# A change to a kernel

A Trainium2 kernel in raw Bass. Each change is traced through the code before it is run; then its result is given, and at the end why.

## The inputs

From the reference program:

~~~python
D_MODEL = 1024
BATCH = 1
SEQ = 1024
DEPTH = 1
N_META = 16
BLK = 128
WINDOW = 128
ROPE_THETA = 10000.0
EPS = 1e-6
NEG_INF = -1e30
SWA_HQ = 8
SWA_HKV = 2
SWA_G = SWA_HQ // SWA_HKV
SWA_DH = 64
DIFF_H = 8
DIFF_DQ = 32
DIFF_DV = 2 * DIFF_DQ
IN_WIDTHS = (SWA_HQ * SWA_DH, SWA_HKV * SWA_DH, SWA_HKV * SWA_DH,
             DIFF_H * 2 * DIFF_DQ, DIFF_H * 2 * DIFF_DQ, DIFF_H * DIFF_DV)
IN_WIDTH = 2304
MIX_WIDTH = SWA_HQ * SWA_DH + DIFF_H * DIFF_DV
N_EXPERTS = 32
TOP_K = 4
D_FF = D_MODEL
SWIGLU_LIMIT = 7.0
SWIGLU_ALPHA = 1.702
MOE_BLK = 128
kernel_name = "hymba_swa_sink_diffattn_gptoss_moe"
_drawn_inputs = setup_inputs
def setup_inputs(seed: int = 0) -> dict:
    key = jax.random.key(seed)
    ks = jax.random.split(key, 24)
    f32 = jnp.float32
    def nrm(k, shape, s):
        return jax.random.normal(k, shape, f32) * s
    def gain(k, shape):
        return 1.0 + 0.05 * jax.random.normal(k, shape, f32)
    return {
        "x": nrm(ks[0], (BATCH, SEQ, D_MODEL), 1.0),
        "meta_tokens": nrm(ks[1], (N_META, D_MODEL), 1.0),
        "g_attn": gain(ks[2], (DEPTH, D_MODEL)),
        "w_in": nrm(ks[3], (DEPTH, D_MODEL, IN_WIDTH), D_MODEL ** -0.5),
        "g_q_swa": gain(ks[4], (DEPTH, SWA_DH)),
        "g_k_swa": gain(ks[5], (DEPTH, SWA_DH)),
        "g_q_diff": gain(ks[6], (DEPTH, DIFF_DQ)),
        "g_k_diff": gain(ks[7], (DEPTH, DIFF_DQ)),
        "sink_swa": nrm(ks[8], (DEPTH, SWA_HQ), 0.5),
        "lambda_q1": nrm(ks[9], (DEPTH, DIFF_DQ), 0.1),
        "lambda_k1": nrm(ks[10], (DEPTH, DIFF_DQ), 0.1),
        "lambda_q2": nrm(ks[11], (DEPTH, DIFF_DQ), 0.1),
        "lambda_k2": nrm(ks[12], (DEPTH, DIFF_DQ), 0.1),
        "g_diff_head": gain(ks[13], (DEPTH, DIFF_DV)),
        "w_out": nrm(ks[14], (DEPTH, MIX_WIDTH, D_MODEL), MIX_WIDTH ** -0.5),
        "g_ffn": gain(ks[15], (DEPTH, D_MODEL)),
        "w_router": nrm(ks[16], (DEPTH, D_MODEL, N_EXPERTS), D_MODEL ** -0.5),
        "b_router": nrm(ks[17], (DEPTH, N_EXPERTS), 0.01),
        "w_mlp1": nrm(ks[18], (DEPTH, N_EXPERTS, D_MODEL, 2 * D_FF), D_MODEL ** -0.5),
        "b_mlp1": nrm(ks[19], (DEPTH, N_EXPERTS, 2 * D_FF), 0.02),
        "w_mlp2": nrm(ks[20], (DEPTH, N_EXPERTS, D_FF, D_MODEL), D_FF ** -0.5),
        "b_mlp2": nrm(ks[21], (DEPTH, N_EXPERTS, D_MODEL), 0.02),
    }
def setup_inputs(seed=0):
    import zlib
    import numpy as np
    out = dict(_drawn_inputs(seed))
    spreads = {}
    factors = {'g_q_swa': 5.522,
     'g_k_swa': 3.717,
     'sink_swa': 8.0,
     'lambda_q2': 3.492,
     'b_mlp1': 5.73,
     'b_mlp2': 6.584}
    for name, (base, spread) in spreads.items():
        noise = np.random.default_rng([zlib.crc32(name.encode()), seed]).standard_normal(out[name].shape)
        drawn = base * np.exp(spread * noise) if base else spread * noise
        out[name] = __import__('jax').numpy.asarray(drawn.astype(out[name].dtype))
    for name, factor in factors.items():
        out[name] = (out[name] * factor).astype(out[name].dtype)
    return out
~~~

## The kernel

This version passes the check below. Parts that the changes do not touch are left out, as marked.

~~~python
import math
from contextlib import ExitStack
import numpy as np
import concourse.bass as bass
from concourse import mybir
F32 = mybir.dt.float32
F32R = mybir.dt.float32r
I32 = mybir.dt.int32
U32 = mybir.dt.uint32
ALU = mybir.AluOpType
ACT = mybir.ActivationFunctionType
AX = mybir.AxisListType
P = 128
D = 1024
KC = D // P
SEQ = 1024
NT = SEQ // P
N_META = 16
KEYS = SEQ + N_META
EPS = 1e-6
EPS_HEAD = 1e-5
HQ, HKV, DH = 8, 2, 64
G = HQ // HKV
HD, DQ, DV = 8, 32, 64
LAMBDA_INIT = 0.8 - 0.6 * math.exp(0.0)
QA, KA, VA, QD, KD, VD, IN_W = 0, 512, 640, 768, 1280, 1792, 2304
R_KA, R_QD, R_KD, R_W = 512, 640, 1152, 1664
RC = R_W // P
N_EXP, TOP_K = 32, 4
LIMIT, ALPHA = 7.0, 1.702
GLU_LIMIT = LIMIT / (1.0 + math.exp(-ALPHA * LIMIT))
CAP = SEQ
JOB = 2 * P
FEW = P // 2
MAX_JOBS = N_EXP + SEQ * TOP_K // JOB - 1
# ... lines 36 to 38 left out
    n = [0]
    def step(ins):
        n[0] += 1
        ins.then_inc(sem, 1)
        eng.wait_ge(sem, n[0])
    return step
def release(nc, semaphores):
    nc.clear_and_free_semaphores(semaphores)
    nc.all_engine_barrier()
def project(nc, a, v_all, qk_dram):
    with ExitStack() as ctx:
        sb = lambda n, s, d=F32: ctx.enter_context(nc.sbuf_tensor(n, s, d))
        used = []
# ... lines 52 to 86 stand in the diff
                                                        sem("t2_done"), sem("rotated"))
# ... lines 88 to 116 stand in the diff
        def _(sp):
            def load_x(t):
                if t >= 2:
# ... lines 120 to 387 stand in the diff
    def __init__(self, nc, ctx):
        sb = lambda n, s, d=F32: ctx.enter_context(nc.sbuf_tensor(n, s, d))
        self.nc = nc
        self.w_sb = sb("w_out_sb", [P, KC, D])
        self.wr = sb("w_router_sb", [P, KC, N_EXP])
        self.br = sb("b_router_sb", [P, N_EXP])
        self.gd = sb("g_head_sb", [P, DV])
        self.gf = sb("g_ffn_sb", [P, D])
        self.cst = sb("cst", [P, C_W])
        self.ones = sb("ones", [P, P])
        self.landed = ctx.enter_context(nc.semaphore("route_landed"))
    def load(self, sp, a):
        landed = self.landed
        sp.dma_start(self.cst[:, :], a["consts"][:, :]).then_inc(landed, 16)
        sp.dma_start(self.gd[:, :], a["g_diff_head"][0, :].partition_broadcast(P)).then_inc(landed, 16)
        for c in range(2):
            sp.dma_start(self.w_sb[:, 4 * c:4 * c + 4, :],
                         a["w_out"][0, 512 * c:512 * c + 512, :].rearrange("(k p) n -> p k n", p=P)).then_inc(landed, 16)
        sp.dma_start(self.gf[:, :], a["g_ffn"][0, :].partition_broadcast(P)).then_inc(landed, 16)
        sp.dma_start(self.br[:, :], a["b_router"][0, :].partition_broadcast(P)).then_inc(landed, 16)
        with self.nc.allow_non_contiguous_dma("128 byte rows, once"):
            sp.dma_start(self.wr[:, :, :], a["w_router"][0].rearrange("(k p) n -> p k n", p=P)).then_inc(landed, 16)
        sp.dma_start(self.ones[:, :], a["ones"][:, :]).then_inc(landed, 16)
class DiffStacks:
    def __init__(self, nc, ctx):
        sb = lambda n, s, d=F32: ctx.enter_context(nc.sbuf_tensor(n, s, d))
        sem = lambda n: ctx.enter_context(nc.semaphore(n))
        self.q_st = sb("q_st", [P, 2, 2, SEQ], F32R)
        self.k_st = sb("k_st", [P, 2, 2, KEYS], F32R)
        self.ident = sb("ident2", [P, P])
        self.lam = sb("lam", [P, 4, DQ])
        self.const_landed = sem("const_landed2")
        self.st_sem = [sem(f"stack_landed{i}") for i in range(2)]
    def load_small(self, sp, a):
        sp.dma_start(self.ident[:, :], a["consts"][:, 0:P]).then_inc(self.const_landed, 16)
        for i, n in enumerate(("lambda_q1", "lambda_k1", "lambda_q2", "lambda_k2")):
            sp.dma_start(self.lam[:, i, :], a[n][0, :].partition_broadcast(P)).then_inc(self.const_landed, 16)
    def load_head(self, sp, qk_dram, h):
        for j in range(4):
            rows = slice(32 * j, 32 * j + 32)
            for buf, at, part, n in ((self.q_st, R_QD, j % 2, SEQ), (self.k_st, R_KD, j // 2, KEYS)):
                src = qk_dram[part, at + h * 64:at + h * 64 + 64, 0:n].rearrange("(s d) n -> d s n", s=2)
                sp.dma_start(buf[rows, h % 2, :, 0:n].bitcast(F32), src).then_inc(self.st_sem[h % 2], 16)
def attend_diff(nc, a, v_all, mixed, qk_dram, stacks, weights):
    with ExitStack() as ctx:
        sb = lambda n, s, d=F32: ctx.enter_context(nc.sbuf_tensor(n, s, d))
        sem = lambda n: ctx.enter_context(nc.semaphore(n))
        ps = lambda n, s: ctx.enter_context(nc.psum_tensor(n, s, F32))
        q_st, k_st, ident, lam = stacks.q_st, stacks.k_st, stacks.ident, stacks.lam
        const_landed, st_sem = stacks.const_landed, stacks.st_sem
        e = sb("e", [P, 2, 2, KEYS])
        dsb = sb("dsb", [P, 2, KEYS])
# ... lines 440 to 442 left out
        meta_s = sb("meta_s", [P, 2, 2 * NT, N_META])
# ... lines 444 to 464 left out
        U = HD * NT
        NG = U // 4
        STEPS = U + 8
        block = ctx.enter_context(nc.Block())
        copied_in = lambda n: (n - 9) // 4 if n >= 9 and (n - 9) % 4 == 0 and (n - 9) // 4 < NG else None
        back_in = lambda n: copied_in(n - 1)
        order = [("scores", 0)]
        for n in range(STEPS):
            if 2 <= n <= U + 1:
                order.append(("meta", n - 2))
# ... lines 475 to 480 left out
        def _(sp):
# ... lines 482 to 486 left out
        def _(act):
# ... lines 488 to 495 left out
            for n in range(STEPS):
                for i in range(2):
                    if n < U:
# ... lines 499 to 503 left out
                        act.activation(e[:, n % 2, i, 0:SEQ], S(i), ACT.Exp, bias=nm[:, k:k + 1],
                                       accum_out=ls[:, n % 2, 0, i:i + 1]).then_inc(s_used, 1)
                        act.activation(e[:, n % 2, i, SEQ:KEYS], meta_s[:, (n // NT) % 2, 2 * (n % NT) + i, :], ACT.Exp,
                                       bias=nm[:, k:k + 1], accum_out=ls[:, n % 2, 1, i:i + 1]).then_inc(exp_done, 1)
# ... lines 508 to 511 left out
                if g is not None:
# ... lines 513 to 515 left out
                    act.copy(ot[:, :], o_ps[0:DV, :]).then_inc(ot_done, 1)
        @block.vector
        def _(dve):
            step = chained(dve, dve_chain)
            dve.wait_ge(const_landed, 16 * 5)
            for i in range(2):
                dve.tensor_tensor_reduce(lam[:, 2 * i, :], lam[:, 2 * i, :], lam[:, 2 * i + 1, :], 1.0, 0.0,
                                         ALU.mult, ALU.add, lw[:, i:i + 1]).then_inc(lam_dots, 1)
# ... lines 524 to 534 left out
            def maximum(n, i):
# ... lines 536 to 545 left out
                at = 2 * (n % NT) + i
# ... lines 547 to 593 left out
        def _(pool):
# ... lines 595 to 607 left out
        def _(pe):
# ... lines 609 to 679 left out
def attend_window(nc, a, v_all, mixed, qk_dram, stacks):
    with ExitStack() as ctx:
        sb = lambda n, s, d=F32: ctx.enter_context(nc.sbuf_tensor(n, s, d))
        sem = lambda n: ctx.enter_context(nc.semaphore(n))
# ... lines 684 to 692 left out
        ident = sb("ident3", [P, P])
# ... lines 694 to 696 left out
        xs = sb("xsink", [P, 2, G])
# ... lines 698 to 712 left out
        U = NT * HKV
# ... lines 714 to 716 left out
        before = [sum(nchunk[:u]) for u in range(U + 1)]
# ... lines 718 to 720 left out
        def _(sp):
            def load_piece(i):
                (q0, q1), cols = pieces[i]
                for part in range(2):
                    rows = slice(64 * part, 64 * part + 64)
                    src = qk_dram[part, 0:HQ * DH, q0:q1].rearrange("(h d) n -> d h n", d=DH)
                    sp.dma_start(q_st[rows, :, q0:q1].bitcast(F32), src).then_inc(piece_landed[i], 16)
                    for twice in range(2):
                        for k0, k1 in cols:
                            src = qk_dram[part, R_KA:R_KA + HKV * DH, k0:k1].rearrange("(h d) n -> d h n", d=DH)
                            dst = k_st[64 * twice:64 * twice + 64, part, :, k0:k1]
# ... lines 732 to 743 left out
        def _(pe):
            pe.wait_ge(landed, 16 * 3)
            def scores(u):
# ... lines 747 to 750 left out
                k0, nb = bands[t][0] * P, (nchunk[u] - 1) * P
# ... lines 752 to 869 left out
        sb = lambda n, s, d=F32: ctx.enter_context(nc.sbuf_tensor(n, s, d))
        sem = lambda n: ctx.enter_context(nc.semaphore(n))
        ps = lambda n, s: ctx.enter_context(nc.psum_tensor(n, s, F32))
        w_sb, wr, br, gd, gf = weights.w_sb, weights.wr, weights.br, weights.gd, weights.gf
        cst, ones, landed = weights.cst, weights.ones, weights.landed
        xs = sb("xs4", [P, 2, D])
        hsq = sb("hsq", [P, HD * DV])
        hs = sb("hs4", [P, HD])
        hr = sb("hr4", [P, HD])
# ... lines 879 to 882 left out
        ss = sb("ss4", [P, NT])
        rs = sb("rs4", [P, NT])
        eps = sb("eps4", [P, 2])
# ... lines 886 to 894 left out
        dst = sb("dst", [P, NT, TOP_K])
# ... lines 896 to 909 left out
        hs_done, hstd_done, head_done = sem("hs4_done"), sem("hstd4_done"), sem("head_done")
        tm_ready, mt_a, mt_v = sem("tm_ready"), sem("mt_act"), sem("mt_dve")
        o_ready, h2_done = sem("o4_ready"), sem("h2_done")
        ss_done, std_done, v_done = sem("ss4_done"), sem("std4_done"), sem("v_done")
# ... lines 914 to 923 left out
            def load_x(t):
                if t >= 2:
                    sp.wait_ge(h2_done, 2 * (t - 1))
                sp.dma_start(xs[:, t % 2, :], a["x"][0, t * P:(t + 1) * P, :]).then_inc(x_sem[t % 2], 16)
# ... lines 928 to 960 left out
            def head_std(t):
                act.wait_ge(hs_done, t + 1)
                act.activation(hr[:, :], hs[:, :], ACT.Sqrt, bias=eps[:, 1:2], scale=1.0 / DV).then_inc(hstd_done, 1)
# ... lines 964 to 1003 left out
            def heads(t):
                m = mixed[:, t, 512:1024]
                v = m.rearrange("p (h d) -> p h d", d=DV)
                step(dve.tensor_tensor(hsq[:, :], m, m, ALU.mult))
                if t >= 1:
                    dve.wait_ge(head_done, t)
                dve.tensor_reduce(hs[:, :], hsq[:, :].rearrange("p (h d) -> p h d", d=DV), AX.X, ALU.add).then_inc(hs_done, 1)
                dve.wait_ge(hstd_done, t + 1)
                step(dve.reciprocal(hr[:, :], hr[:, :]))
                step(dve.tensor_tensor(v, v, hr[:, :].unsqueeze(2).broadcast_to((P, HD, DV)), ALU.mult))
                dve.tensor_tensor(v, v, gd[:, :].unsqueeze(1).broadcast_to((P, HD, DV)), ALU.mult).then_inc(head_done, 1)
# ... lines 1015 to 1027 left out
            def normalise(t):
                dve.wait_ge(std_done, t + 1)
                step(dve.reciprocal(rs[:, t:t + 1], rs[:, t:t + 1]))
                dve.scalar_tensor_tensor(out=vs[:, t % 2, :], in0=h2[:, t % 2, :], scalar=rs[:, t:t + 1], in1=gf[:, :],
                                         op0=ALU.mult, op1=ALU.mult).then_inc(v_done, 1)
# ... lines 1033 to 1176 left out
def experts(nc, a, jobs, onehot, v_dram, slot_dram, y_dram):
    with ExitStack() as ctx:
        sb = lambda n, s, d=F32: ctx.enter_context(nc.sbuf_tensor(n, s, d))
        sem = lambda n: ctx.enter_context(nc.semaphore(n))
        ps = lambda n, s: ctx.enter_context(nc.psum_tensor(n, s, F32))
        NP = 12
        RAW, SPL, AHEAD = 6, 4, 3
        PK = KC // 2
        raw = sb("raw", [P, RAW, PK * 512])
        whi = sb("whi", [P, SPL, PK * 512], F32R)
        wlo = sb("wlo", [P, SPL, PK * 512], F32R)
# ... lines 1188 to 1194 left out
        low = sb("low_rows", [FEW, 512])
# ... lines 1196 to 1204 left out
        ident = sb("ident5", [P, P])
# ... lines 1206 to 1208 left out
        G, LIN = 0, 1
        w_landed = [sem(f"w_landed{i}") for i in range(RAW)]
        const_landed, setup = sem("const_landed5"), sem("setup5")
        hi_done, lo_done, w_used = sem("hi_split"), sem("lo_split"), sem("w_used")
# ... lines 1213 to 1584 left out
            def product(bank, xh, xl, half, kc, s, at, few, start, stop):
                hi, lo = whi[:, s, at:at + 512], wlo[:, s, at:at + 512]
                if few and half:
                    ins = pe.matmul(bank, xh[:, 1, kc, :], hi, start=start, stop=stop, skip_group_check=True)
                    ins = pe.matmul(bank[0:FEW], xh[:, 1, kc, 0:FEW], lo, start=False, stop=stop, skip_group_check=True)
                    return ins
                pe.matmul(bank, xh[:, half, kc, :], hi, start=start, stop=False, skip_group_check=True)
                pe.matmul(bank, xh[:, half, kc, :], lo, start=False, stop=False, skip_group_check=True)
                return pe.matmul(bank, xl[:, half, kc, :], hi, start=False, stop=stop, skip_group_check=True)
# ... lines 1594 to 1689 left out
        sb = lambda n, s, d=F32: ctx.enter_context(nc.sbuf_tensor(n, s, d))
        sem = lambda n: ctx.enter_context(nc.semaphore(n))
# ... lines 1692 to 1724 left out
def build(nc, a, out):
    dram = lambda n, s, d=F32: nc.dram_tensor(n, s, d, kind="Internal").ap()
    qk_dram = dram("qk_dram", [2, R_W, KEYS])
# ... lines 1728 to 1730 left out
    with nc.sbuf_tensor("gates", [P, NT, TOP_K], F32) as gates, nc.sbuf_tensor("jobs", [1, 4, NJ], I32) as jobs, \
            nc.sbuf_tensor("onehot", [P, NJ], F32) as onehot:
        with nc.sbuf_tensor("v_all", [P, NT + 1, 640], F32) as v_all:
# ... lines 1734 to 1744 left out
    cols = []
# ... lines 1746 to 1784 left out
~~~

## The check

Each version is built for the chip and then run in the instruction-level simulator with its race detector on. The run must end, and the outputs must be finite and agree with the reference within bounds. A version can fail by a data race, a semaphore race, a deadlock, NaN or inf, wrong values, a read of memory that it has not written, or a refusal by the build. The simulator fills memory that was never written with NaN and refuses most reads of bytes that still belong to an earlier tile.

## Change 1, to the kernel above

~~~diff
--- before.py
+++ after.py
@@ -52,35 +52,53 @@
         def sem(n):
             used.append(nc.alloc_semaphore(n + "_in"))
             return used[-1]
-        w_sb = sb("w_in_sb", [P, KC, IN_W])
+        T = NT + 1
+        RAW, RING, GW = 4, 14, 512
+        LATE = 2 * KC - RING
+        groups = [(VD, VD + 512, None, 0, 0), (QD, QD + 512, R_QD, DQ, 0), (KD, KD + 512, R_KD, DQ, 1),
+                  (QA, QA + 512, 0, DH, 0), (KA, KA + 256, R_KA, DH, 1)]
+        NG = len(groups)
+        rows = [P] * NT + [N_META]
+        items = [(g, t) for g in range(NG) for t in range(T) if t < NT or groups[g][0] not in (QD, QA)]
+        NI = len(items)
+        first_of = [items.index((g, 0)) for g in range(NG)]
+        last_of = [max(i for i in range(NI) if items[i][0] == g) for g in range(NG)]
+        FH = first_of[1]
+        NP = NG * KC
+        raw = sb("w_in_raw", [P, RAW, GW])
+        whi = sb("w_in_hi", [P, RING, GW], F32R)
+        wlo = sb("w_in_lo", [P, RING, GW], F32R)
         xs = sb("xs", [P, 2, D])
-        us = sb("us", [P, 2, D])
-        ut = sb("ut", [P, 2, KC, P])
+        us = sb("us", [P, D])
+        ut_hi = sb("ut_hi", [P, KC, KEYS], F32R)
+        ut_lo = sb("ut_lo", [P, KC, KEYS], F32R)
         g_sb = sb("g_attn_sb", [P, D])
         rope = sb("rope_sb", [P, NT + 1, 96])
         gains = sb("gains_sb", [P, 2, DH])
         gaind = sb("gaind_sb", [P, 2, DQ])
         ident = sb("ident1", [P, P])
-        pr = sb("pr", [P, 2, IN_W])
-        qn = sb("qn", [P, R_W])
-        t1 = sb("t1", [P, R_W])
-        t2 = sb("t2", [P, R_W])
-        ro = sb("ro", [P, 2, R_W])
-        hi = sb("qk_hi", [P, 2, RC, P], F32R)
-        lo = sb("qk_lo", [P, 2, RC, P], F32R)
-        ss = sb("ss1", [P, NT + 1])
-        rs = sb("rs1", [P, NT + 1])
-        hs = sb("hs", [P, 42])
-        hr = sb("hr", [P, 42])
+        pr = sb("pr", [P, 2, GW])
+        sq = sb("sq", [P, GW])
+        qn = sb("qn", [P, 2, GW])
+        t1 = sb("t1", [P, GW])
+        t2 = sb("t2", [P, GW])
+        ro = sb("ro", [P, 2, GW])
+        hi = sb("qk_hi", [P, 2, 4, P], F32R)
+        lo = sb("qk_lo", [P, 2, 4, P], F32R)
+        ss = sb("ss1", [P, T])
+        rs = sb("rs1", [P, T])
+        hs = sb("hs", [P, 16])
+        hr = sb("hr", [P, 16])
         eps = sb("eps1", [P, 1])
         ptu = ctx.enter_context(nc.psum_tensor("ptu", [P, 2, 512], F32))
         ptq = ctx.enter_context(nc.psum_tensor("ptq", [P, 2, 512], F32))
         pp = ctx.enter_context(nc.psum_tensor("pp", [P, 4, 512], F32))
-        w_in_sem = [sem(f"w_landed{k}") for k in range(KC)]
+        w_landed = [sem(f"w_landed{k}") for k in range(RAW)]
+        w_hi, w_lo, w_used = sem("w_hi_split"), sem("w_lo_split"), sem("w_used")
         x_sem = [sem(f"x_landed{i}") for i in range(2)]
         const_landed, consts_set = sem("const_landed"), sem("consts_set")
         ss_done, std_done, rs_done, u_done = sem("ss_done"), sem("std_done"), sem("rs_done"), sem("u_done")
-        ut_ps, ut_a, ut_v = sem("u_transposed"), sem("ut_copied_act"), sem("ut_copied_dve")
+        ut_ps, uhi_done, ulo_done = sem("u_transposed"), sem("ut_hi_done"), sem("ut_lo_done")
         proj_ps, proj_out = sem("proj_ready"), sem("proj_copied")
         sq_done, hs_done, hstd_done = sem("head_squares"), sem("head_sums"), sem("head_std")
         qn_done, gain_done, t1_done, t2_done, ro_done = (sem("qn_done"), sem("gain_done"), sem("t1_done"),
@@ -88,29 +106,18 @@
         qk_ps, hi_done, lo_done = sem("qk_transposed"), sem("hi_done"), sem("lo_done")
         qk_stored = [sem(f"qk_stored{i}") for i in range(2)]
         dve_chain = sem("dve_chain1")
-        T = NT + 1
-        rows = [P] * NT + [N_META]
-        colgroups = [[(0, 512), (512, 1024), (1024, 1536), (1536, 2048), (2048, 2304)]] * NT + \
-                    [[(512, 768), (1280, 1792), (1792, 2304)]]
-        chunks = [list(range(RC))] * NT + [[4, 9, 10, 11, 12]]
-        tgroups = [[c[i:i + 4] for i in range(0, len(c), 4)] for c in chunks]
-        ngroups_before = [sum(len(x) for x in colgroups[:t]) for t in range(T + 1)]
-        ntg_before = [sum(len(x) for x in tgroups[:t]) for t in range(T + 1)]
-        turned_after = [{}] + [{2: (0, 1), 3: (2, 3)}] * (NT - 1) + [{2: (0, 1, 2, 3)}]
-        heads_a = [(0, 10)] * NT + [(8, 10)]
-        heads_d = [(0, 32)] * NT + [(16, 32)]
-        gain_ops = [4] * NT + [2]
-        def view_a(ap, t):
-            h0, h1 = heads_a[t]
-            return ap[:, h0 * DH:h1 * DH].rearrange("p (h d) -> p h d", d=DH)
-        def view_d(ap, t, base):
-            h0, h1 = heads_d[t]
-            return ap[:, base + h0 * DQ:base + h1 * DQ].rearrange("p (h d) -> p h d", d=DQ)
-        def halves(ap, t, base):
-            r = rows[t]
-            va = view_a(ap[0:r], t).rearrange("p h (s d) -> p h s d", s=2)
-            vd = view_d(ap[0:r], t, base).rearrange("p h (s d) -> p h s d", s=2)
-            return va, vd
+        def heads(i):
+            g, t = items[i]
+            c0, c1, at, d, gain = groups[g]
+            w = 2 * DH if c0 == KA else c1 - c0
+            return rows[t], w, d, gain, (0 if d == DH else 2 * 32)
+        def split_heads(ap, d):
+            return ap.rearrange("p (h d) -> p h d", d=d)
+        def split_halves(ap, d):
+            return ap.rearrange("p (h s d) -> p h s d", s=2, d=d // 2)
+        def cols(i):
+            t = items[i][1]
+            return slice(t * P, t * P + rows[t])
         ctx.callback(release, nc, used)
         block = ctx.enter_context(nc.Block())
         @block.sync
@@ -120,268 +127,293 @@
                     sp.wait_ge(u_done, t - 1)
                 src = a["x"][0, t * P:(t + 1) * P, :] if t < NT else a["meta_tokens"][:, :]
                 sp.dma_start(xs[0:rows[t], t % 2, :], src).then_inc(x_sem[t % 2], 16)
+            def load_w(p):
+                g, k = divmod(p, KC)
+                c0, c1 = groups[g][0:2]
+                if p >= RAW:
+                    sp.wait_ge(w_lo, p - RAW + 1)
+                sp.dma_start(raw[:, p % RAW, 0:c1 - c0], a["w_in"][0, k * P:(k + 1) * P, c0:c1]
+                             ).then_inc(w_landed[p % RAW], 16)
             load_x(0)
             sp.dma_start(g_sb[:, :], a["g_attn"][0, :].partition_broadcast(P)).then_inc(const_landed, 16)
             sp.dma_start(ident[:, :], a["consts"][:, 0:P]).then_inc(const_landed, 16)
+            for p in range(RAW):
+                load_w(p)
             load_x(1)
-            for k in range(KC):
-                sp.dma_start(w_sb[:, k, :], a["w_in"][0, k * P:(k + 1) * P, :]).then_inc(w_in_sem[k], 16)
-                if k == 0:
-                    sp.dma_start(rope[:, 0:NT, :], a["rope"][0:SEQ, :].rearrange("(t p) n -> p t n", p=P)
-                                 ).then_inc(const_landed, 16)
-                    sp.dma_start(rope[0:N_META, NT, :], a["rope"][SEQ:KEYS, :]).then_inc(const_landed, 16)
-                    for i, n in enumerate(("g_q_swa", "g_k_swa")):
-                        sp.dma_start(gains[:, i, :], a[n][0, :].partition_broadcast(P)).then_inc(const_landed, 16)
-                    for i, n in enumerate(("g_q_diff", "g_k_diff")):
-                        sp.dma_start(gaind[:, i, :], a[n][0, :].partition_broadcast(P)).then_inc(const_landed, 16)
-            load_x(2)
-            stored = [0, 0]
-            for t in range(T):
-                r = rows[t]
-                if t + 3 < T:
-                    load_x(t + 3)
-                sp.wait_ge(hi_done, ntg_before[t + 1])
-                sp.wait_ge(lo_done, ntg_before[t + 1])
-                c0 = t * P
+            sp.dma_start(rope[:, 0:NT, :], a["rope"][0:SEQ, :].rearrange("(t p) n -> p t n", p=P)
+                         ).then_inc(const_landed, 16)
+            sp.dma_start(rope[0:N_META, NT, :], a["rope"][SEQ:KEYS, :]).then_inc(const_landed, 16)
+            for i, n in enumerate(("g_q_swa", "g_k_swa")):
+                sp.dma_start(gains[:, i, :], a[n][0, :].partition_broadcast(P)).then_inc(const_landed, 16)
+            for i, n in enumerate(("g_q_diff", "g_k_diff")):
+                sp.dma_start(gaind[:, i, :], a[n][0, :].partition_broadcast(P)).then_inc(const_landed, 16)
+            for p in range(RAW, KC):
+                load_w(p)
+            for t in range(2, T):
+                load_x(t)
+                load_w(KC + t - 2)
+            at = KC + T - 2
+            for h in range(NI - FH):
+                if at < NP:
+                    load_w(at)
+                    at += 1
+                g, t = items[FH + h]
+                r, w = heads(FH + h)[0:2]
+                c = groups[g][2] // P
+                sp.wait_ge(hi_done, h + 1)
+                sp.wait_ge(lo_done, h + 1)
                 for part, buf in ((0, hi), (1, lo)):
-                    dst = qk_dram[part].rearrange("(c p) n -> p c n", p=P)[:, :, c0:c0 + r]
-                    for x0, x1 in ([(0, RC)] if t < NT else [(4, 5), (9, 13)]):
-                        sp.dma_start(dst[:, x0:x1, :], buf[:, t % 2, x0:x1, 0:r].bitcast(F32)).then_inc(qk_stored[t % 2], 16)
-                        stored[t % 2] += 16
+                    dst = qk_dram[part].rearrange("(c p) n -> p c n", p=P)[:, c:c + w // P, t * P:t * P + r]
+                    sp.dma_start(dst, buf[:, h % 2, 0:w // P, 0:r].bitcast(F32)).then_inc(qk_stored[h % 2], 16)
             for i in range(2):
-                sp.wait_ge(qk_stored[i], stored[i])
-        stored_before = [0 if t < 2 else 32 * (t // 2) for t in range(T)]
+                sp.wait_ge(qk_stored[i], 32 * ((NI - FH + 1 - i) // 2))
+        def late(i):
+            g, t = items[i]
+            out = [KC * g + k for k in range(KC - LATE, KC)] if i == first_of[g] and g else []
+            if g + 1 < NG and i - first_of[g] < KC - LATE:
+                out.append(KC * (g + 1) + i - first_of[g])
+            return out
         @block.scalar
         def _(act):
             def norm(t):
                 r = rows[t]
                 act.wait_ge(x_sem[t % 2], 16 * (t // 2 + 1))
-                if t >= 2:
-                    act.wait_ge(ut_ps, 2 * (t - 1))
-                act.activation(us[0:r, t % 2, :], xs[0:r, t % 2, :], ACT.Square, accum_out=ss[0:r, t:t + 1]).then_inc(ss_done, 1)
+                if t >= 1:
+                    act.wait_ge(ut_ps, t)
+                act.activation(us[0:r, :], xs[0:r, t % 2, :], ACT.Square, accum_out=ss[0:r, t:t + 1]).then_inc(ss_done, 1)
                 act.wait_ge(ss_done, t + 1)
                 act.wait_ge(consts_set, 1)
                 act.activation(rs[0:r, t:t + 1], ss[0:r, t:t + 1], ACT.Sqrt, bias=eps[0:r], scale=1.0 / D
                                ).then_inc(std_done, 1)
-            def copy_ut(t):
+            def high_w(p):
+                w = groups[p // KC][1] - groups[p // KC][0]
+                act.wait_ge(w_landed[p % RAW], 16 * (p // RAW + 1))
+                if p >= RING:
+                    act.wait_ge(w_used, p - RING + 1)
+                act.copy(whi[:, p % RING, 0:w], raw[:, p % RAW, 0:w]).then_inc(w_hi, 1)
+            def high_u(t):
                 r = rows[t]
-                act.wait_ge(ut_ps, 2 * t + 1)
-                if t >= 2:
-                    act.wait_ge(proj_ps, ngroups_before[t - 1])
-                act.copy(ut[:, t % 2, 0:4, 0:r], ptu[:, 0, :].rearrange("p (c n) -> p c n", n=P)[:, :, 0:r]
-                         ).then_inc(ut_a, 1)
-            def copy_hi(t, groups):
-                r = rows[t]
-                if t >= 2:
-                    act.wait_ge(qk_stored[t % 2], stored_before[t])
-                for i in groups:
-                    cs = tgroups[t][i]
-                    n = ntg_before[t] + i
-                    act.wait_ge(qk_ps, n + 1)
-                    runs = [cs] if cs[-1] - cs[0] == len(cs) - 1 else [cs[:1], cs[1:]]
-                    at = 0
-                    for run in runs:
-                        ins = act.copy(hi[:, t % 2, run[0]:run[-1] + 1, 0:r],
-                                       ptq[:, n % 2, at * P:(at + len(run)) * P].rearrange("p (c n) -> p c n", n=P)[:, :, 0:r])
-                        at += len(run)
-                    ins.then_inc(hi_done, 1)
+                act.wait_ge(ut_ps, t + 1)
+                act.copy(ut_hi[:, :, t * P:t * P + r], ptu[:, :, :].rearrange("p b (c n) -> p (b c) n", n=P)[:, :, 0:r]
+                         ).then_inc(uhi_done, 1)
+            def evict(i):
+                g, t = items[i]
+                r, w = rows[t], groups[g][1] - groups[g][0]
+                act.wait_ge(proj_ps, i + 1)
+                if g == 0:
+                    act.copy(v_all[0:r, t, 128:640], pp[0:r, i % 4, 0:512]).then_inc(proj_out, 1)
+                else:
+                    h = i - FH
+                    if h >= 2:
+                        act.wait_ge(qn_done, h - 1)
+                        act.wait_ge(sq_done, h - 1)
+                    act.copy(pr[0:r, h % 2, 0:w], pp[0:r, i % 4, 0:w]).then_inc(proj_out, 1)
+            def head_std(i):
+                r, w, d = heads(i)[0:3]
+                act.wait_ge(hs_done, i - FH + 1)
+                act.activation(hr[0:r, 0:w // d], hs[0:r, 0:w // d], ACT.Sqrt, bias=eps[0:r], scale=1.0 / d
+                               ).then_inc(hstd_done, 1)
+            def high_qk(i):
+                h = i - FH
+                r, w = heads(i)[0:2]
+                act.wait_ge(qk_ps, h + 1)
+                if h >= 2:
+                    act.wait_ge(qk_stored[h % 2], 32 * (h // 2))
+                act.copy(hi[:, h % 2, 0:w // P, 0:r], ptq[:, h % 2, 0:w].rearrange("p (c n) -> p c n", n=P)[:, :, 0:r]
+                         ).then_inc(hi_done, 1)
             norm(0)
-            copy_ut(0)
+            for p in range(2):
+                high_w(p)
+            high_u(0)
+            for p in range(2, KC):
+                high_w(p)
             norm(1)
-            for t in range(T):
-                r = rows[t]
-                if t >= 2:
-                    act.wait_ge(ro_done, 4 * (t - 1))
-                for i, (c0, c1) in enumerate(colgroups[t]):
-                    n = ngroups_before[t] + i
-                    act.wait_ge(proj_ps, n + 1)
-                    act.copy(pr[0:r, t % 2, c0:c1], pp[0:r, n % 4, 0:c1 - c0]).then_inc(proj_out, 1)
-                    if i == 0 and t + 1 < T:
-                        copy_ut(t + 1)
-                    if i == 0 and t + 2 < T:
-                        norm(t + 2)
-                    if i in turned_after[t]:
-                        copy_hi(t - 1, turned_after[t][i])
-                act.wait_ge(hs_done, t + 1)
-                act.activation(hr[0:r, :], hs[0:r, :], ACT.Sqrt, bias=eps[0:r]).then_inc(hstd_done, 1)
-            copy_hi(T - 1, range(len(tgroups[T - 1])))
+            for m in range(NI + 5):
+                if 1 <= m <= NI:
+                    evict(m - 1)
+                if FH <= m - 4 < NI:
+                    high_qk(m - 4)
+                if m < NI:
+                    g, t = items[m]
+                    for p in late(m):
+                        high_w(p)
+                    if g == 0:
+                        if t + 1 < T:
+                            high_u(t + 1)
+                        if t + 2 < T:
+                            norm(t + 2)
+                if FH <= m - 1 < NI:
+                    head_std(m - 1)
         @block.vector
         def _(dve):
             step = chained(dve, dve_chain)
-            dve.memset(hs[:, :], 1.0)
             dve.memset(eps[:, :], EPS).then_inc(consts_set, 1)
-            dve.wait_ge(const_landed, 16 * 8)
-            step(dve.tensor_scalar(gains[:, 0, :], gains[:, 0, :], DH ** -0.5, None, ALU.mult))
-            step(dve.tensor_scalar(gaind[:, 0, :], gaind[:, 0, :], DQ ** -0.5, None, ALU.mult))
             def norm(t):
                 r = rows[t]
                 dve.wait_ge(std_done, t + 1)
                 dve.reciprocal(rs[0:r, t:t + 1], rs[0:r, t:t + 1]).then_inc(rs_done, 1)
                 dve.wait_ge(rs_done, t + 1)
-                if t >= 2:
-                    dve.wait_ge(ut_ps, 2 * (t - 1))
-                dve.scalar_tensor_tensor(out=us[0:r, t % 2, :], in0=xs[0:r, t % 2, :], scalar=rs[0:r, t:t + 1],
+                if t == 0:
+                    dve.wait_ge(const_landed, 16 * 8)
+                dve.scalar_tensor_tensor(out=us[0:r, :], in0=xs[0:r, t % 2, :], scalar=rs[0:r, t:t + 1],
                                          in1=g_sb[0:r, :], op0=ALU.mult, op1=ALU.mult).then_inc(u_done, 1)
-            def copy_ut(t):
+            def low_w(p):
+                w = groups[p // KC][1] - groups[p // KC][0]
+                dve.wait_ge(w_hi, p + 1)
+                dve.tensor_tensor(wlo[:, p % RING, 0:w], raw[:, p % RAW, 0:w], whi[:, p % RING, 0:w].bitcast(F32), ALU.subtract
+                                  ).then_inc(w_lo, 1)
+            def low_u(t):
                 r = rows[t]
-                dve.wait_ge(ut_ps, 2 * t + 2)
-                if t >= 2:
-                    dve.wait_ge(proj_ps, ngroups_before[t - 1])
-                dve.tensor_copy(ut[:, t % 2, 4:8, 0:r], ptu[:, 1, :].rearrange("p (c n) -> p c n", n=P)[:, :, 0:r]
-                                ).then_inc(ut_v, 1)
-            def head_sums(t):
-                r = rows[t]
-                (a0, a1), (d0, d1) = heads_a[t], heads_d[t]
-                dve.wait_ge(sq_done, 2 * (t + 1))
-                step(dve.tensor_reduce(hs[0:r, a0:a1], view_a(t1[0:r], t), AX.X, ALU.add))
-                step(dve.tensor_reduce(hs[0:r, 10 + d0:10 + d1], view_d(t1[0:r], t, R_QD), AX.X, ALU.add))
-                step(dve.tensor_scalar(hs[0:r, a0:a1], hs[0:r, a0:a1], 1.0 / DH, None, ALU.mult))
-                dve.tensor_scalar(hs[0:r, 10 + d0:10 + d1], hs[0:r, 10 + d0:10 + d1], 1.0 / DQ, None,
-                                  ALU.mult).then_inc(hs_done, 1)
-            def rotate(t):
-                r = rows[t]
-                (a0, a1), (d0, d1) = heads_a[t], heads_d[t]
-                dve.wait_ge(hstd_done, t + 1)
-                step(dve.reciprocal(hr[0:r, :], hr[0:r, :]))
-                if t >= 1:
-                    dve.wait_ge(t1_done, 2 * t)
-                    dve.wait_ge(t2_done, 4 * t)
-                dve.tensor_tensor(view_a(qn[0:r], t), view_a(pr[0:r, t % 2], t),
-                                  hr[0:r, a0:a1].unsqueeze(2).broadcast_to((r, a1 - a0, DH)), ALU.mult).then_inc(qn_done, 1)
-                dve.tensor_tensor(view_d(qn[0:r], t, R_QD), view_d(pr[0:r, t % 2], t, QD),
-                                  hr[0:r, 10 + d0:10 + d1].unsqueeze(2).broadcast_to((r, d1 - d0, DQ)), ALU.mult).then_inc(qn_done, 1)
-                dve.wait_ge(gain_done, sum(gain_ops[:t + 1]))
-                qa, qd = halves(qn, t, R_QD)
-                ta, td = halves(t1, t, R_QD)
-                sa, sd = halves(t2, t, R_QD)
-                oa, od = halves(ro[:, t % 2], t, R_QD)
-                for q, o, h, c, n in ((qa, ta, a1 - a0, 0, 32), (qd, td, d1 - d0, 64, 16)):
-                    cos = rope[0:r, t, c:c + n].unsqueeze(1).broadcast_to((r, h, n))
-                    for s in range(2):
-                        ins = dve.tensor_tensor(o[:, :, s, :], q[:, :, s, :], cos, ALU.mult)
-                    ins.then_inc(t1_done, 1)
-                dve.wait_ge(t1_done, 2 * (t + 1))
-                dve.wait_ge(t2_done, 4 * (t + 1))
-                if t >= 2:
-                    dve.wait_ge(qk_ps, ntg_before[t - 1])
-                for o, x, y in ((oa, ta, sa), (od, td, sd)):
-                    dve.tensor_tensor(o[:, :, 0, :], x[:, :, 0, :], y[:, :, 0, :], ALU.subtract).then_inc(ro_done, 1)
-                    dve.tensor_tensor(o[:, :, 1, :], x[:, :, 1, :], y[:, :, 1, :], ALU.add).then_inc(ro_done, 1)
-            def low(t):
-                r = rows[t]
-                if t >= 2:
-                    dve.wait_ge(qk_stored[t % 2], stored_before[t])
-                for i, cs in enumerate(tgroups[t]):
-                    n = ntg_before[t] + i
-                    dve.wait_ge(hi_done, n + 1)
-                    runs = [cs] if cs[-1] - cs[0] == len(cs) - 1 else [cs[:1], cs[1:]]
-                    at = 0
-                    for run in runs:
-                        k = slice(run[0], run[-1] + 1)
-                        ins = dve.tensor_tensor(lo[:, t % 2, k, 0:r],
-                                                ptq[:, n % 2, at * P:(at + len(run)) * P].rearrange("p (c n) -> p c n", n=P)[:, :, 0:r],
-                                                hi[:, t % 2, k, 0:r].bitcast(F32), ALU.subtract)
-                        at += len(run)
-                    ins.then_inc(lo_done, 1)
+                dve.wait_ge(uhi_done, t + 1)
+                n = slice(t * P, t * P + r)
+                dve.tensor_tensor(ut_lo[:, :, n], ptu[:, :, :].rearrange("p b (c n) -> p (b c) n", n=P)[:, :, 0:r],
+                                  ut_hi[:, :, n].bitcast(F32), ALU.subtract).then_inc(ulo_done, 1)
+            def head_sums(i):
+                r, w, d = heads(i)[0:3]
+                h = i - FH
+                dve.wait_ge(sq_done, h + 1)
+                if h >= 1:
+                    dve.wait_ge(hstd_done, h)
+                dve.tensor_reduce(hs[0:r, 0:w // d], split_heads(sq[0:r, 0:w], d), AX.X, ALU.add).then_inc(hs_done, 1)
+            def normalise(i):
+                r, w, d = heads(i)[0:3]
+                h, nh = i - FH, w // d
+                dve.wait_ge(hstd_done, h + 1)
+                step(dve.reciprocal(hr[0:r, 0:nh], hr[0:r, 0:nh]))
+                if h >= 2:
+                    dve.wait_ge(t2_done, 2 * (h - 1))
+                dve.tensor_tensor(split_heads(qn[0:r, h % 2, 0:w], d), split_heads(pr[0:r, h % 2, 0:w], d),
+                                  hr[0:r, 0:nh].unsqueeze(2).broadcast_to((r, nh, d)), ALU.mult).then_inc(qn_done, 1)
+            def rotate(i):
+                r, w, d, _, c = heads(i)
+                h, nh, t = i - FH, w // d, items[i][1]
+                dve.wait_ge(gain_done, h + 1)
+                q, x, y, o = (split_halves(b, d) for b in (qn[0:r, h % 2, 0:w], t1[0:r, 0:w], t2[0:r, 0:w], ro[0:r, h % 2, 0:w]))
+                cos = rope[0:r, t, c:c + d // 2].unsqueeze(1).broadcast_to((r, nh, d // 2))
+                for s in range(2):
+                    ins = dve.tensor_tensor(x[:, :, s, :], q[:, :, s, :], cos, ALU.mult)
+                ins.then_inc(t1_done, 1)
+                dve.wait_ge(t1_done, h + 1)
+                dve.wait_ge(t2_done, 2 * (h + 1))
+                if h >= 2:
+                    dve.wait_ge(qk_ps, h - 1)
+                dve.tensor_tensor(o[:, :, 0, :], x[:, :, 0, :], y[:, :, 0, :], ALU.subtract).then_inc(ro_done, 1)
+                dve.tensor_tensor(o[:, :, 1, :], x[:, :, 1, :], y[:, :, 1, :], ALU.add).then_inc(ro_done, 1)
+            def low_qk(i):
+                h = i - FH
+                r, w = heads(i)[0:2]
+                dve.wait_ge(hi_done, h + 1)
+                if h >= 2:
+                    dve.wait_ge(qk_stored[h % 2], 32 * (h // 2))
+                dve.tensor_tensor(lo[:, h % 2, 0:w // P, 0:r], ptq[:, h % 2, 0:w].rearrange("p (c n) -> p c n", n=P)[:, :, 0:r],
+                                  hi[:, h % 2, 0:w // P, 0:r].bitcast(F32), ALU.subtract).then_inc(lo_done, 1)
             norm(0)
-            copy_ut(0)
+            for p in range(2):
+                low_w(p)
+            low_u(0)
+            for p in range(2, KC):
+                low_w(p)
             norm(1)
-            for t in range(T):
-                if t + 1 < T:
-                    copy_ut(t + 1)
-                if t + 2 < T:
-                    norm(t + 2)
-                if t >= 1:
-                    low(t - 1)
-                head_sums(t)
-                rotate(t)
-            low(T - 1)
+            step(dve.tensor_scalar(gains[:, 0, :], gains[:, 0, :], DH ** -0.5, None, ALU.mult))
+            dve.tensor_scalar(gaind[:, 0, :], gaind[:, 0, :], DQ ** -0.5, None, ALU.mult).then_inc(consts_set, 1)
+            for m in range(NI + 5):
+                if FH <= m - 4 < NI:
+                    low_qk(m - 4)
+                if m < NI:
+                    g, t = items[m]
+                    for p in late(m):
+                        low_w(p)
+                    if g == 0:
+                        if t + 1 < T:
+                            low_u(t + 1)
+                        if t + 2 < T:
+                            norm(t + 2)
+                if FH <= m - 1 < NI:
+                    head_sums(m - 1)
+                    normalise(m - 1)
+                if FH <= m - 2 < NI:
+                    rotate(m - 2)
         @block.gpsimd
         def _(pool):
+            pool.wait_ge(consts_set, 2)
             pool.wait_ge(const_landed, 16 * 8)
-            for t in range(T):
-                r = rows[t]
-                (a0, a1), (d0, d1) = heads_a[t], heads_d[t]
-                pool.wait_ge(proj_out, ngroups_before[t + 1])
-                if t >= 1:
-                    pool.wait_ge(ro_done, 4 * t)
-                pool.tensor_tensor(view_a(t1[0:r], t), view_a(pr[0:r, t % 2], t), view_a(pr[0:r, t % 2], t),
-                                   ALU.mult).then_inc(sq_done, 1)
-                pool.tensor_tensor(view_d(t1[0:r], t, R_QD), view_d(pr[0:r, t % 2], t, QD),
-                                   view_d(pr[0:r, t % 2], t, QD), ALU.mult).then_inc(sq_done, 1)
-                vw = v_all[0:r, t, :]
-                pool.tensor_copy(vw[:, 0:128], pr[0:r, t % 2, VA:VA + 128])
-                pool.tensor_copy(vw[:, 128:640], pr[0:r, t % 2, VD:VD + 512])
-                pool.wait_ge(qn_done, 2 * (t + 1))
-                for h0, h1, g in ((0, 8, 0), (8, 10, 1)):
-                    if h0 >= a0:
-                        v = qn[0:r, h0 * DH:h1 * DH].rearrange("p (h d) -> p h d", d=DH)
-                        pool.tensor_tensor(v, v, gains[0:r, g, :].unsqueeze(1).broadcast_to((r, h1 - h0, DH)),
-                                           ALU.mult).then_inc(gain_done, 1)
-                for h0, h1, g in ((0, 16, 0), (16, 32, 1)):
-                    if h0 >= d0:
-                        v = qn[0:r, R_QD + h0 * DQ:R_QD + h1 * DQ].rearrange("p (h d) -> p h d", d=DQ)
-                        pool.tensor_tensor(v, v, gaind[0:r, g, :].unsqueeze(1).broadcast_to((r, h1 - h0, DQ)),
-                                           ALU.mult).then_inc(gain_done, 1)
-                pool.wait_ge(gain_done, sum(gain_ops[:t + 1]))
-                if t >= 1:
-                    pool.wait_ge(ro_done, 4 * t)
-                qa, qd = halves(qn, t, R_QD)
-                sa, sd = halves(t2, t, R_QD)
-                for q, o, h, c, n in ((qa, sa, a1 - a0, 32, 32), (qd, sd, d1 - d0, 80, 16)):
-                    sin = rope[0:r, t, c:c + n].unsqueeze(1).broadcast_to((r, h, n))
-                    for s in range(2):
-                        pool.tensor_tensor(o[:, :, s, :], q[:, :, 1 - s, :], sin, ALU.mult).then_inc(t2_done, 1)
+            def squares(i):
+                r, w = heads(i)[0:2]
+                h = i - FH
+                pool.wait_ge(proj_out, i + 1)
+                if h >= 1:
+                    pool.wait_ge(hs_done, h)
+                if items[i][0] == NG - 1:
+                    pool.tensor_copy(v_all[0:r, items[i][1], 0:128], pr[0:r, h % 2, 128:256])
+                pool.tensor_tensor(sq[0:r, 0:w], pr[0:r, h % 2, 0:w], pr[0:r, h % 2, 0:w], ALU.mult).then_inc(sq_done, 1)
+            def gain_and_sine(i):
+                r, w, d, gain, c = heads(i)
+                h, nh, t = i - FH, w // d, items[i][1]
+                pool.wait_ge(qn_done, h + 1)
+                v = split_heads(qn[0:r, h % 2, 0:w], d)
+                table = gains if d == DH else gaind
+                pool.tensor_tensor(v, v, table[0:r, gain, :].unsqueeze(1).broadcast_to((r, nh, d)), ALU.mult).then_inc(gain_done, 1)
+                pool.wait_ge(gain_done, h + 1)
+                if h >= 1:
+                    pool.wait_ge(ro_done, 2 * h)
+                q, y = split_halves(qn[0:r, h % 2, 0:w], d), split_halves(t2[0:r, 0:w], d)
+                sin = rope[0:r, t, c + d // 2:c + d].unsqueeze(1).broadcast_to((r, nh, d // 2))
+                for s in range(2):
+                    pool.tensor_tensor(y[:, :, s, :], q[:, :, 1 - s, :], sin, ALU.mult).then_inc(t2_done, 1)
+            for m in range(FH + 1, NI + 5):
+                if FH <= m - 1 < NI:
+                    squares(m - 1)
+                if FH <= m - 2 < NI:
+                    gain_and_sine(m - 2)
         @block.tensor
         def _(pe):
             def transpose_u(t):
                 r = rows[t]
                 pe.wait_ge(u_done, t + 1)
-                for b in range(2):
-                    if t >= 1:
-                        pe.wait_ge((ut_a, ut_v)[b], t)
-                    for c in range(4):
-                        k = 4 * b + c
-                        ins = pe.transpose(ptu[:, b, c * P:c * P + r], us[0:r, t % 2, k * P:(k + 1) * P], ident[0:r, 0:r])
-                    ins.then_inc(ut_ps, 1)
-            def transpose_qk(t, groups):
-                r = rows[t]
-                pe.wait_ge(ro_done, 4 * (t + 1))
-                for i in groups:
-                    n = ntg_before[t] + i
-                    if n >= 2:
-                        pe.wait_ge(lo_done, n - 1)
-                    for j, c in enumerate(tgroups[t][i]):
-                        ins = pe.transpose(ptq[:, n % 2, j * P:j * P + r], ro[0:r, t % 2, c * P:(c + 1) * P], ident[0:r, 0:r])
-                    ins.then_inc(qk_ps, 1)
-            def product(t, i, k):
-                r, (c0, c1), n = rows[t], colgroups[t][i], ngroups_before[t] + i
-                ins = pe.matmul(pp[0:r, n % 4, 0:c1 - c0], ut[:, t % 2, k, 0:r], w_sb[:, k, c0:c1],
-                                start=(k == 0), stop=(k == KC - 1))
-                if k == KC - 1:
+                if t >= 1:
+                    pe.wait_ge(ulo_done, t)
+                for k in range(KC):
+                    ins = pe.transpose(ptu[:, k // 4, (k % 4) * P:(k % 4) * P + r], us[0:r, k * P:(k + 1) * P], ident[0:r, 0:r])
+                ins.then_inc(ut_ps, 1)
+            def transpose_qk(i):
+                h = i - FH
+                r, w = heads(i)[0:2]
+                pe.wait_ge(ro_done, 2 * (h + 1))
+                if h >= 2:
+                    pe.wait_ge(lo_done, h - 1)
+                for c in range(w // P):
+                    ins = pe.transpose(ptq[:, h % 2, c * P:c * P + r], ro[0:r, h % 2, c * P:(c + 1) * P], ident[0:r, 0:r])
+                ins.then_inc(qk_ps, 1)
+            def products(i, k0, k1):
+                g, t = items[i]
+                r, w = rows[t], groups[g][1] - groups[g][0]
+                out = pp[0:r, i % 4, 0:w]
+                for k in range(k0, k1):
+                    s = (KC * g + k) % RING
+                    if i == first_of[g]:
+                        pe.wait_ge(w_lo, KC * g + k + 1)
+                    pe.matmul(out, ut_hi[:, k, cols(i)], whi[:, s, 0:w], start=(k == 0), stop=False)
+                    pe.matmul(out, ut_hi[:, k, cols(i)], wlo[:, s, 0:w], start=False, stop=False)
+                    ins = pe.matmul(out, ut_lo[:, k, cols(i)], whi[:, s, 0:w], start=False, stop=(k == KC - 1))
+                    if i == last_of[g] and k < KC - 1:
+                        ins.then_inc(w_used, 1)
+                if k1 == KC:
                     ins.then_inc(proj_ps, 1)
             pe.wait_ge(const_landed, 16 * 8)
             transpose_u(0)
-            pe.wait_ge(ut_a, 1)
-            pe.wait_ge(ut_v, 1)
-            for k in range(KC):
-                pe.wait_ge(w_in_sem[k], 16)
-                for i in range(4):
-                    product(0, i, k)
-            for t in range(T):
-                pe.wait_ge(ut_a, t + 1)
-                pe.wait_ge(ut_v, t + 1)
-                for i in range(len(colgroups[t])):
-                    n = ngroups_before[t] + i
-                    if n >= 4:
-                        pe.wait_ge(proj_out, n - 3)
-                        for k in range(KC):
-                            product(t, i, k)
-                    if i == 0 and t + 1 < T:
+            for m in range(NI + 3):
+                if m < NI:
+                    g, t = items[m]
+                    if g == 0:
+                        pe.wait_ge(ulo_done, t + 1)
+                    if m >= 4:
+                        pe.wait_ge(proj_out, m - 3)
+                    products(m, 0, KC // 2)
+                    if g == 0 and t + 1 < T:
                         transpose_u(t + 1)
-                    if i in turned_after[t]:
-                        transpose_qk(t - 1, turned_after[t][i])
-            transpose_qk(T - 1, range(len(tgroups[T - 1])))
+                    products(m, KC // 2, KC)
+                if FH <= m - 3 < NI:
+                    transpose_qk(m - 3)
 C_ID, C_TRI, C_EXP, C_BASE, C_JOB, C_STEP, C_W = 0, 128, 256, 288, 320, 384, 388
 class RouteWeights:
     LOADS = 8
~~~

### Trace

1. Inventory, in diff order.
   - Buffers: `w_sb` becomes `raw` (4 slots) plus the `whi`/`wlo` rings (14 slots). `ut` becomes full-length `ut_hi`/`ut_lo`. `us` loses its second slot. `pr`, `qn`, `t1`, `t2`, `ro`, `hi`, `lo` shrink to 512-wide groups.
   - Semaphores: `w_landed[4]`, `w_hi`, `w_lo`, `w_used`, `uhi_done`, `ulo_done` replace `w_in_sem[8]`, `ut_a`, `ut_v`.
   - Index tables: `items`, `first_of`, `last_of`, `heads`, `cols`.
   - SP: weight pieces stream through `load_w`; stores go per item.
   - `late(i)` places the weight splits among the items.
   - ACT: `high_w`, `high_u`, `evict`, `head_std`, `high_qk`.
   - DVE: `low_w`, `low_u`, `head_sums`, `normalise`, `rotate`, `low_qk`.
   - Pool: `squares`, `gain_and_sine`.
   - PE: `products` with three F32R matmuls per k, and the transposes.

2. Constants. QD (g=1) and QA (g=3) have 8 items; the other groups have 9. So NI = 43, `first_of` = [0, 9, 17, 26, 34], `last_of` = [8, 16, 25, 33, 42], FH = 9, NP = 40, `LATE` = 16 − 14 = 2.

3. Does space grow? The old large buffers total about 185,500 bytes per partition. The new ones are raw 8192, rings 57344, ut pair 66560, xs 8192, us 4096, g_sb 4096, tables and ident 4736, pr 4096, sq 2048, qn 4096, t1 and t2 4096, ro 4096, hi and lo 8192, which is 179,840 bytes. The allocation shrinks. PSUM stays at 2 + 2 + 4 banks.

4. Are the constants written before use? Eight DMAs increment `const_landed`: g, ident, two rope, four gains. DVE waits for 128 in `norm(0)`, ahead of the gain scaling. `consts_set` reaches 1 at the eps memset and 2 at the `gaind` scaling, and pool waits for 2. The removed `hs` memset is not missed, because `head_sums` writes `hs[0:r, 0:w // d]`, exactly what `head_std` reads.

5. Are the ptu banks shared safely? PE fills both and increments `ut_ps`. ACT `high_u` waits for `ut_ps`, DVE `low_u` waits for `uhi_done`, and PE's next transpose waits for `ulo_done`. That is one engine at a time, which closes the PSUM collision the Trainium skill's PSUM page warns of. For `us`, ACT's Square waits `ut_ps >= t`, so PE has finished reading the earlier tile.

6. Is `pr` overwritten too early? `evict(i)` with h ≥ 2 waits for `qn_done >= h-1` and `sq_done >= h-1`. Pool's V copy precedes the square on the same queue, and each Q7 core works through its share of consecutive instructions in order, so completion of the square covers the copy. That suspicion closes.

7. The weight stream on SP, from its program order. Of the weights, pieces 0 to 3 come first, then load_x(1) and the rope and gain constants, then pieces 4 to 7. `for t in range(2, T)` issues `load_w(KC + t - 2)`, that is p = 8 to 14. Then `at = KC + T - 2` = 15. In the item loop each trip issues one `load_w(at)` while `at < NP`, and after it
   `sp.wait_ge(hi_done, h + 1)` and `sp.wait_ge(lo_done, h + 1)`.
   So h = 0 issues p = 15 and waits for `hi_done >= 1`; only h = 1 issues p = 16.

8. When does ACT want each piece? `late(i)` gives m = 0..5 the pieces 8..13. At m = 9, `i == first_of[1]` gives 14 and 15, and `i - first_of[g] < KC - LATE` adds 8·2 + 0 = 16. So late(9) = [14, 15, 16], m = 10 takes 17, and m = 14 takes 21.

9. Are the early pieces free of a stall? At m = 5 ACT needs p = 13, issued after load_x(7), which waits `u_done >= 6`, meaning norm(5), traced by DVE at m = 3. That is met. p = 14 follows load_x(8), waiting `u_done >= 7`, norm(6) at m = 4; its raw slot needs `w_lo >= 11`, low_w(10) at m = 2. p = 15 needs `w_lo >= 12`, low_w(11) at m = 3. Everything through p = 15 gets issued.
   Ring reuse: high_w(14) waits `w_used >= 1` and high_w(15) waits for 2. PE gives seven increments at item 8, whose waits are `ulo_done >= 9`, low_u(8) on DVE at m = 7, and `proj_out >= 5`, evict(4), done by ACT at m = 5. Those are met too.

10. Now p = 16 on ACT at m = 9: `act.wait_ge(w_landed[p % RAW], 16 * (p // RAW + 1))` is `w_landed[0] >= 80`. Pieces 0, 4, 8 and 12 bring `w_landed[0]` to 64. The fifth 16 comes only from load_w(16).

11. Who lets SP reach load_w(16)? It needs `hi_done >= 1`. The only increment is in `high_qk`, called on ACT under `FH <= m - 4 < NI`, first at m = 13 for item 9. ACT runs its queue in program order, and the PSUM page of the Trainium skill gives ScalarE a strict FIFO. So m = 13 lies behind the wait of m = 9.

12. Could another path break the ring? No other line calls `load_w` for p = 16, and nothing else increments `w_landed[0]` or `hi_done`. DVE at m = 9 sits in low_w(16), waiting `w_hi >= 17`, so `lo_done` cannot advance either. PE proceeds to item 12, which waits `proj_out >= 9` (evict(8), done at ACT m = 9), and then needs evict(9) for item 13, or `ro_done` for `transpose_qk(9)` at m = 12; neither arrives. The cycle is ACT waiting on SP's DMA and SP waiting on ACT's copy, on every schedule.

13. A second cycle lies further on. `w_used` gets an increment only for `k < KC - 1`, seven per group. high_w(21) at m = 14 wants 21 − 14 + 1 = 8, which first comes at item 16. PE must pass `transpose_qk(12)` at m = 15 before it, and rotate(12) sits behind low_w(21) on DVE. That too would stop, but p = 16 is met earlier.

14. Weighing. Steps 3 to 6 show no race, no unwritten read and no space problem among the changed accesses. Step 12 is certain, independent of timing, and early, before any q or k is stored. The forecast is a hang: SP waits for `hi_done` while ACT waits for the sixteenth-index weight piece.

Verdict before the run: it deadlocks (chance of passing: 3 in 100).

### Result

The version deadlocked.

~~~text
DeadlockException: Deadlock detected!
simulate(): machine quiescent with 47 timeline(s) still parked — deadlock:
  core 0 I-105: parked on SemWait { wait: SyncWait { sync_type: semaphore, id: 129, ant_name: Some("hi_done_in"), wait_mode: sem_ge_imm, wait_value: Some(1), wait_reg: None }, receive_overhead_ns: 0 }
  core 0 I-1572: parked on SemWait { wait: SyncWait { sync_type: semaphore, id: 119, ant_name: Some("proj_copied_in"), wait_mode: sem_ge_imm, wait_value: Some(10), wait_reg: None }, receive_overhead_ns: 35 }
  core 0 I-2323: parked on SemWait { wait: SyncWait { sync_type: semaphore, id: 127, ant_name: Some("rotated_in"), wait_mode: sem_ge_imm, wait_value: Some(2), wait_reg: None }, receive_overhead_ns: 29 }
~~~

## Trying a fix

Steps 7 to 12: `hi_done` at 1 is SP's first store, `proj_copied` at 10 the pool's `squares(9)`, `rotated` at 2 PE's `transpose_qk(9)`. SP must issue pieces through 19 before that store. Step 13's seven-per-group count needs mending too; the print gives three parked waits of 47.

~~~diff
--- before.py
+++ after.py
@@ -153,5 +153,7 @@
                 load_x(t)
                 load_w(KC + t - 2)
-            at = KC + T - 2
+            at = KC + T + 3
+            for p in range(KC + T - 2, at):
+                load_w(p)
             for h in range(NI - FH):
                 if at < NP:
@@ -190,5 +192,9 @@
                 act.wait_ge(w_landed[p % RAW], 16 * (p // RAW + 1))
                 if p >= RING:
-                    act.wait_ge(w_used, p - RING + 1)
+                    g, k = divmod(p - RING, KC)
+                    if k < KC - 1:
+                        act.wait_ge(w_used, (KC - 1) * g + k + 1)
+                    else:
+                        act.wait_ge(proj_ps, last_of[g] + 1)
                 act.copy(whi[:, p % RING, 0:w], raw[:, p % RAW, 0:w]).then_inc(w_hi, 1)
             def high_u(t):
~~~

Trip h now issues piece 20 + h; its store needs the pieces of items through 12 + h, such as 24 at h = 5 and 32 at h = 14, all issued by then. Each load's `w_lo` wait is met without a later store. The ring waits count seven increments per group and take `proj_ps` for the eighth piece. No buffer grows. The remaining risk is a race or wrong value that the early stop hid. Chance of passing: 85 in 100.

The patched version failed with a data race.

~~~text
RaceCondition: Single-core race (core 0)
WRITE(t1) without proper synchronization with prior op READ(t1) which is DVE instruction #334, but this WRITE is only synchronized with DVE instructions through #333.
Prior Instruction I-1548 : DVE TensorTensor wait:S[qk_transposed_in]>=31 out=[dt.float32@ro_set:[[1024, 128], [64, 2], [1, 32]]] in=[dt.float32@t1_set:[[512, 128], [64, 2], [1, 32]], dt.float32@t2_set:[[512, 128], [64, 2], [1, 32]]] op=AluOpType.subtract  update:S[rotated_in]++1
Current Instruction I-1554 : DVE TensorTensor wait:S[gain_done_in]>=34 out=[dt.float32@t1_set:[[512, 16], [64, 2], [1, 32]]] in=[dt.float32@qn_set+512:[[1024, 16], [64, 2], [1, 32]], dt.float32@rope_sb_set+768:[[864, 16], [0, 2], [1, 32]]] op=AluOpType.mult 
~~~

### A second try, on top of the first

The deadlock is gone: the run gets to the last item, and a race that it hid shows. I-1554 is `rotate(42)`, h = 33, by its `gain_done` wait of 34 and its 16 partitions. It writes `t1` while I-1548, the subtract of h = 32, may still read it. The pool raises `gain_done` to 34 before its own wait on `ro_done`, so that wait proves nothing about the subtract. Up to h = 32 `normalise` stands between two calls of `rotate`, and its `step` waits for DVE's reciprocal, queued after the earlier reads. At m = 44 no `normalise` is left. The change's new `rotate` order set this off. A repair needs `ro_done >= 2 * h` before the first `t1` write, which covers the subtract and the add.

~~~diff
--- before.py
+++ after.py
@@ -295,4 +295,6 @@
                 h, nh, t = i - FH, w // d, items[i][1]
                 dve.wait_ge(gain_done, h + 1)
+                if h >= 1:
+                    dve.wait_ge(ro_done, 2 * h)
                 q, x, y, o = (split_halves(b, d) for b in (qn[0:r, h % 2, 0:w], t1[0:r, 0:w], t2[0:r, 0:w], ro[0:r, h % 2, 0:w]))
                 cos = rope[0:r, t, c:c + d // 2].unsqueeze(1).broadcast_to((r, nh, d // 2))
~~~

Both reads of `t1` by the previous `rotate` increment `ro_done`, so the wait for 2h orders them before the new write. DVE issued those increments earlier in its own queue, so no cycle arises. The other buffers of the last items have their own waits: `ro` on `qk_ps`, `t2` on `ro_done`, `lo` on `qk_stored`. What remains open is a wrong value that only the end of the run compares. Chance of passing: 87 in 100.

The patched version passed the check.

The run confirms that the deadlock and the `t1` race are gone and the values agree; the patched version was not run on a chip. Pieces 16 to 20 now precede the first store too, as piece 15 already did, and `ro_done` orders the last `t1` write. Below h = 33 the step in `normalise` already gave that order, so the added wait orders nothing new there. The `w_used` hunk was never tested alone.

## Why change 1 failed

A load must not stand behind a store's wait that needs the load; the rule comes from the code's own waits and the skill page's strict FIFO for ScalarE. Before, every `w_sb` load preceded the first store. A chip would hang too (not run).

A DVE write needs a wait or an explicit drain that covers DVE's own earlier reads of the same bytes, even on one queue, for the race detector; whether a chip would let that DVE write reach `t1` before the read was not tested. Before, Pool waited for `ro_done` ahead of `sq_done`, which DVE awaited before rewriting `t1`.

The trace in hindsight. The forecast was right. Steps 7, 8, 10 and 11 decide it, and step 12 closes the cycle. Pool's `proj_out` wait is not named there, but follows from the same missing `evict(9)`.

Step 13's second cycle was not run alone, but its arithmetic holds: seven `w_used` increments after group 0, eight wanted by `high_w(21)`, the eighth at item 16 behind `transpose_qk(12)`.

Step 14's "show no race" among the changed accesses is false. Steps 3 to 6 did not trace the reuse of `t1` between rotations, and the first try's run reported a race there at the last item, where no `normalise` stands between.

To carry over. When one queue both streams loads and stores results, check for each load placed behind a store's wait that the engines which must satisfy that wait do not need the load earlier in their own order. Then check the last trips of a pipelined loop, where a stage whose wait protected a buffer may have run out.
